# A change to a kernel

A Trainium2 kernel in raw Bass. Each change is traced through the code before it is run; then its result is given, and at the end why.

## The inputs

From the reference program:

~~~python
D_MODEL = 1024
BATCH = 1
SEQ = 256
DEPTH = 2
HEAD_DIM = 64
ATT_HEADS = D_MODEL // 128
ATT_WIDTH = ATT_HEADS * HEAD_DIM
DILATED_CONFIGS = ((128, 1), (512, 4), (2048, 16))
BLOCK = 128
ROPE_THETA = 10000.0
RWKV_HEAD = 64
RWKV_HEADS = D_MODEL // 128
RWKV_WIDTH = RWKV_HEADS * RWKV_HEAD
DECAY_LORA = 64
AAA_LORA = 64
GATE_LORA = 128
RWKV_COLS = 3 * RWKV_WIDTH + DECAY_LORA + AAA_LORA + GATE_LORA
GMLP_CHUNK = 128
GMLP_GROUPS = 8
GMLP_WIDTH = D_MODEL // 2
GMLP_GROUP_DIM = GMLP_WIDTH // GMLP_GROUPS
N_BRANCH = 3
IN_COLS = 3 * ATT_WIDTH + RWKV_COLS + 2 * GMLP_WIDTH + N_BRANCH * D_MODEL
D_FF = 2816
CONV_WIDTH = 3
RMS_EPS = 1e-6
LN_EPS = 1e-5
GN_EPS = 64e-5
N_HEADS = 8
KV_HEADS = 2
GROUP = N_HEADS // KV_HEADS
Q_DIM = N_HEADS * HEAD_DIM
KV_DIM = KV_HEADS * HEAD_DIM
WINDOW = 128
NUM_BUCKETS = 32
MAX_DISTANCE = 128
CONV_DIM = 512
CONV_WIDTH_2 = 31
N_BRANCHES = 2
GATE_DIM = N_BRANCHES * D_MODEL
PLE_DIM = 256
NEG_INF = -1e9
def setup_inputs(seed=0):
    out = dict(first_inputs(seed))
    for name, value in second_inputs(seed + 1).items():
        if name != "x":
            out[name + "_2"] = value
    return out
def setup_inputs(seed=0):
    import zlib
    import numpy as np
    out = dict(_drawn_inputs(seed))
    spreads = {}
    factors = {'norm_mix': 3.244,
     'rwkv_w_up': 8.0,
     'rwkv_a0': 8.0,
     'rwkv_k_k': 6.893,
     'rwkv_k_a': 5.451,
     'rwkv_gn_w': 8.0,
     'rwkv_gn_b': 8.0,
     'gmlp_ln_g': 8.0,
     'gmlp_ln_b': 8.0,
     'gmlp_b_s': 6.561,
     'ffn_conv_b': 8.0,
     'rel_bias_2': 8.0,
     'norm_ffn1_2': 5.476,
     'norm_mix_2': 6.201,
     'q_norm_2': 8.0,
     'k_norm_2': 8.0,
     'sink_2': 8.0,
     'conv_b_2': 12.279,
     'conv_ln_g_2': 20.535,
     'conv_ln_b_2': 20.197,
     'norm_ffn2_2': 6.141,
     'norm_pe_2': 64.0}
    for name, (base, spread) in spreads.items():
        noise = np.random.default_rng([zlib.crc32(name.encode()), seed]).standard_normal(out[name].shape)
        drawn = base * np.exp(spread * noise) if base else spread * noise
        out[name] = __import__('jax').numpy.asarray(drawn.astype(out[name].dtype))
    for name, factor in factors.items():
        out[name] = (out[name] * factor).astype(out[name].dtype)
    return out
~~~

## The kernel

This version passes the check below. Parts that the changes do not touch are left out, as marked.

~~~python
import math
from contextlib import ExitStack
import numpy as np
import concourse.bass as bass
from concourse import mybir
from concourse.alu_op_type import AluOpType as ALU
ACT = mybir.ActivationFunctionType
AX = mybir.AxisListType
F32 = mybir.dt.float32
F32R = mybir.dt.float32r
MUL, ADD, SUB, MAX, MIN = ALU.mult, ALU.add, ALU.subtract, ALU.max, ALU.min
S = 256
# ... lines 13 to 15 left out
KF = 22
# ... lines 17 to 93 left out
    half, exact = 16, 8
# ... lines 95 to 112 left out
        self.instruction, self.banks = instruction, banks
    def then_inc(self, sig, *names, frees=None):
        sig.n += sig.step
        for name in names:
            sig.at[name] = sig.n
        if frees is not None:
            self.banks.freed[frees] = (sig, names[0])
        if self.instruction is not None:
            self.instruction.then_inc(sig.handle, sig.step)
# ... lines 122 to 129 left out
        before, self.last[pool[n]] = self.last[pool[n]], use
# ... lines 131 to 137 left out
    def wait_ge(self, sig, name=None):
        if name is None:
            v = sig.n
        else:
            assert self.e is None or name in sig.at, name
            v = sig.at.get(name, 0)
        if v > self.seen.get(id(sig), 0):
            self.seen[id(sig)] = v
            if self.e is not None:
                self.e.wait_ge(sig.handle, v)
# ... lines 148 to 156 left out
    def tt(self, out, a, b, op):
        return self.done(lambda e: e.tensor_tensor(out, a, b, op))
# ... lines 159 to 183 left out
    def act(self, out, in_, f, bias=None, scale=1.0, acc=None):
        kw = {}
        if bias is not None:
            kw["bias"] = bias
        if acc is not None:
            kw["accum_out"] = acc
        return self.done(lambda e: e.activation(out, in_, f, scale=scale, **kw))
class Flow:
    def __init__(self, at_block, ada):
        self.n, self.at_block, self.sides, self.flags = 0, at_block, {}, set()
        self.mods = {(0, 0), (0, 1)}
        self.pause = self.slow = False
# ... lines 196 to 224 left out
    def finish(self, name):
# ... lines 226 to 231 left out
    def need(self, l, g):
        self.pause = False
        while (l, g) not in self.mods:
            next(self.ada)
def ada_order(f, step):
    for l in range(L):
        for m in range(0 if l else FIRST, 48):
            while f.pause:
                yield
            step(l, m)
# ... lines 242 to 248 stand in the diff
def rwkv_steps(l):
    s = [("mix",), ("square",), "next", "next", ("lora", 0), ("lora", 1), "next", ("length",), "next", ("decay",), ("gate",),
         "next", ("scan", 0), "next", ("scan", 1), "next", ("middle",), "next", ("powers",), "next", ("until", ("z", l, 5)), ("keys",), "next",
         ("rate",), ("tok", "V", 0), "next", ("scale",), ("tok", "V", 1), "next", ("receive",), ("tok", "B", 0), "next",
         ("bonus",), ("tok", "K", 0), "next", "next", "next", ("until", ("ln", l)), ("bonus sum",), "next", ("flag", ("prep", l))]
# ... lines 254 to 287 left out
def main_order():
    s = []
    for l in range(L):
        s += [("start1", l), ("z first", l)] if l else [("pause", True), ("start",)]
        for p in (6, 2, 3, 0, 1, 4, 5):
            s += [("z", l, p), ("flag", ("z", l, p))]
            if p == (3 if l else 0):
                s += [("rwkv", l), ("pause", True)]
        if l == 0:
            s += [("bias table",)]
        s += [("gmlp v", l), ("token norm", l), ("gmlp u", l, 0), ("gmlp u", l, 1), ("gate", l, 2, 0),
              ("until", ("ln", l)), ("spatial", l), ("gate", l, 2, 1), ("gmlp y", l), ("flag", ("gmlp", l)),
              ("pause", False), ("gate", l, 2, 2), ("gate", l, 2, 3), ("until", ("prep", l))]
# ... lines 301 to 308 stand in the diff
        s += [("f first", 1, l)] + [("f", 1, l, m) for m in range(KF + 2)] + [("f down", 1, l, p) for p in range(4)]
        s += [("mixer2", l), ("c", l, 0), ("c", l, 1), ("c", l, 2), ("conv2", l), ("c", l, 3), ("c last", l), ("rcol", l)]
        s += [("qkv", l, p) for p in range(3)] + [("v2", l), ("qk norm", l), ("attention2", l)]
        s += [("gate2", l, p) for p in range(8)] + [("gate2 last", l), ("finish", ("att2", l))]
        s += [("attn out", l, p) for p in range(4)] + [("finish", ("conv2", l))]
        s += [("conv out", l, p) for p in range(4)] + [("wo", l, p) for p in range(4)]
        s += [("f first", 2, l)] + [("f", 2, l, m) for m in range(KF + 2)] + [("f down", 2, l, p) for p in range(4)]
# ... lines 316 to 323 left out
def build(nc, T):
    ctx = ExitStack()
    order = []
    with ctx:
# ... lines 328 to 338 left out
        hw = place("h", 4096, F32R)
# ... lines 340 to 353 left out
        def alias(name, a, n, dt=F32R):
            return place(name, n * 256, dt, at=base + a * KB)
        def t256(ap, k):
            return ap[k] if isinstance(ap, list) else ap[:, k * 256:(k + 1) * 256]
# ... lines 358 to 369 left out
        def two(ap):
            return ap.rearrange("p (j t) -> p j t", j=2)
# ... lines 372 to 384 left out
        pe_main, v_main, a_main, g_main = (signal(f"{e}_main") for e in ("pe", "dve", "act", "pool"))
# ... lines 386 to 396 left out
            signal(f"dma_{n}", 16) for n in ("c_row", "par0", "par", "cst0", "cst1", "cst", "lora", "small", "bias2", "scr", "p", "p_out",
                                             "p_back", "out"))
        negw0, halfa0 = sml[:, 32:40], sml[:, 40:48]
        gsc, ghalf, omu = sml[:, 112:120], sml[:, 136:144], sml[:, 208:222]
        lora, wsT, lnb = un(45, 4), un(53, 4), un(61, 4)
        w3 = by_h(wsT, 8)
# ... lines 403 to 409 stand in the diff
        def shift1(l, k):
            return mod[:, l * 48 + k:l * 48 + k + 1]
        def shift2(l, k):
            return mod[:, l * 48 + 24 + k:l * 48 + 25 + k]
        def next_norm(kind, l):
            gfg = sml[:, 184:192]
            if kind == "wout":
                return ("n2", l), None, None, None
            if kind == "down":
                return (("n1", 1), None, None, None) if l == 0 else (("f1", 0), lambda k: gfg[:, k:k + 1], hh, hl)
            if kind == "f down 1":
                return ("mx", l), lambda k: P("norm_mix_2", l, k), hh, hl
            if kind == "wo":
                return ("f2", l), lambda k: P("norm_ffn2_2", l, k), hh, hl
            if kind == "f down 2":
                return ("pl", l), lambda k: P("norm_pe_2", l, k), ph, pl
            if kind == "ple" and l == 0:
                return ("f1", 1), lambda k: P("norm_ffn1_2", 1, k), hh, hl
# ... lines 428 to 480 left out
        PT2 = un(36, 8).rearrange("p (s a t) -> p s a t", s=4, a=2)
        mx2, nm2, rs2, es2 = sml[:, 144:152], sml[:, 152:160], sml[:, 160:168], sml[:, 168:176]
        cacc, cyc, cy2 = un(16, 4), un(20, 4), un(24, 4)
        diag = [un(61, 4)[:, i * 128:(i + 1) * 128] for i in range(8)]
        pf, pfh, pfl = un(49, 2), alias("pfh", 51, 2), alias("pfl", 57, 2)
        pp, ppq = [un(73, 8), un(97, 8)], un(81, 8)
# ... lines 487 to 492 stand in the diff
            pass
        def tensor_program(e):
            pe = Line(e, ps)
            def take(pool, use):
                before = ps.take(pool, use)
                if before in ps.freed:
# ... lines 499 to 532 left out
            def h_in(norm):
                return (lambda k: t256(hh, k), lambda k: t256(hl, k), lambda k: pe.wait_ge(v_main, ("h", norm, k)))
# ... lines 535 to 583 left out
            def ffn_in(i, l, ms, turns):
                outs = [(("f", i, l, m, j), j * FF + m * 128) for m in ms for j in range(2)]
                wide(f"w_ffn{i}_in_2", l, hw, outs, turns, ready=lambda k: pe.wait_ge(v_main, ("h", (f"f{i}", l), k)))
# ... lines 587 to 622 left out
            def rwkv(l):
# ... lines 624 to 646 left out
                def x(c):
# ... lines 648 to 658 left out
                    for g in range(2):
                        for m in range(4):
                            h = 2 * m + g
                            for t in range(2):
                                part = slice(64 * t, 64 * t + 64)
                                i = pe.mm(outs[g][part, m * 64:(m + 1) * 64], NK[:, h, part], VT[:, h * 64:(h + 1) * 64],
# ... lines 665 to 900 left out
            def ys(sig, name, h=ysh, low=ysl):
                return lambda k: t256(h, k), lambda k: t256(low, k), lambda k: pe.wait_ge(sig, name(k))
            def updates(kind, name, l, p, cols, x, ready, nk, together=False):
                uses = [(kind, l, 2 * p + j) for j in range(2)]
                outs = []
                turns = [(k, j) for k in range(nk) for j in range(2)] if together else [(k, j) for j in range(2) for k in range(nk)]
                for k, j in turns:
                    if k == 0:
                        outs.append(take(WIDE, uses[j]))
                    o = outs[j]
                    wh, wl, ends = tile([(name, l, k, cols[j])])
                    ready(k)
                    pe.mm(t256(o, 0), wl, t256(x, 2 * k), k == 0, False)
                    i = pe.mm(o, wh, t512(x, k), False, k == nk - 1)
                    names = ends + ([uses[j]] if k == nk - 1 else [])
                    if names:
                        i.then_inc(pe_main, *names)
                    if ends:
                        f.tick()
# ... lines 920 to 928 left out
            for item in ORDER:
                what, q = item[0], item[1:]
                if what in ("flag", "until", "finish", "pause", "slow"):
# ... lines 932 to 935 left out
                    elif what == "finish":
                        f.finish(q[0])
                    elif what == "pause":
                        f.pause = q[0]
                    else:
                        f.slow = q[0]
                elif what == "pause if":
                    f.pause = q[0] in f.mods
                elif what == "need":
                    f.need(*q)
# ... lines 946 to 959 left out
                elif what == "start1":
                    l = q[0]
                    f.need(l, 0)
                    f.need(l, 1)
# ... lines 964 to 975 left out
                elif what == "rwkv":
                    f.chain(item, rwkv_steps(q[0]), rwkv(q[0]))
# ... lines 978 to 1016 left out
                elif what == "branch0":
                    l, m = q
                    o = take(MAIN, item)
                    proj(o[:, 0:256], "w_in", l, ("c", I_GATE + m * 128), h_in(("n1", l)))
                    proj(o[:, 256:512], ("w_branch", 0), l, ("c", m * 128), ys(v_at, lambda k: ("att", l, k // 2)), 4, [item])
                elif what == "branch1":
                    l, p = q
                    pair(GEN, item, ("w_branch", 1), l, [("c", (2 * p + j) * 128) for j in range(2)],
# ... lines 1025 to 1031 stand in the diff
                    if l == 0:
                        p_proj(0, [0])
                    else:
                        flips(ONE, [0])
                    squares(("n2", l), ["sum", 6, 7])
                    if l == 0:
# ... lines 1038 to 1044 left out
                elif what == "up":
                    l, m = q
                    if 2 <= m < KF:
                        pair(WIDE, item, "ffn_w_up", l, [("c", m * 128), ("c", FF + m * 128)], h_in(("n2", l)))
                    if m == 12:
                        f.need(l, 5)
                    if l == L - 1 and 12 <= m < 15:
                        flips(ONE, [m - 7])
                elif what == "down":
                    l, p = q
                    updates(what, "ffn_w_down", l, p, [2 * p, 2 * p + 1], actw,
                            lambda k: pe.wait_ge(v_main, ("act", ("n2", l), k)), KF)
# ... lines 1057 to 1060 left out
                elif what == "f":
                    i, l, m = q
                    if 2 <= m < KF:
                        ffn_in(i, l, [m], [(k, n) for n in range(2) for k in range(KD)])
                elif what == "f down":
                    i, l, p = q
                    updates(f"f down {i}", f"w_ffn{i}_out_2", l, p, [2 * p, 2 * p + 1], actw,
                            lambda k: pe.wait_ge(v_main, ("act", (f"f{i}", l), k)), KF)
# ... lines 1069 to 1106 left out
                elif what == "wo":
                    l, p = q
                    updates(what, "w_o_2", l, p, [2 * p, 2 * p + 1],
mw,
# ... lines 1111 to 1120 left out
        def vector_program(e):
            v = Line(e, ps)
            def split(c):
                if PLAIN <= c < NBLK:
                    v.wait_ge(a_main, ("hi", c))
                    v.tt(lo[c % RAW][:, :], raw[c % RAW][:, :], hi[c % HL][:, :].bitcast(F32), SUB).then_inc(v_main, ("lo", c))
# ... lines 1127 to 1147 left out
            def start_low(k):
                v.wait_ge(a_main, ("h", ("n1", 0), k))
                v.tt(t256(hl, k), t256(ht, k), t256(hh, k).bitcast(F32), SUB).then_inc(v_main, ("h", ("n1", 0), k))
# ... lines 1151 to 1160 left out
            def normed(norm, l, shift, beside=()):
# ... lines 1162 to 1164 left out
                for k in range(8):
# ... lines 1166 to 1169 left out
                    v.stt(t256(hl, k), t256(ht, k), shift(l, k), t256(hh, k).bitcast(F32), ADD, SUB).then_inc(
# ... lines 1171 to 1180 left out
            def x_update(kind, l, m, o, use):
                norm, g, h, hl_ = next_norm(kind, l)
                x = t256(xT, m)
                for n, part in enumerate(o):
                    if n:
                        v.wait_ge(v_main, ("x part", norm, m))
                    last = n == len(o) - 1
                    v.stt(x, part, out_scale(kind, l, m), x, MUL, ADD).then_inc(
                        v_main, ("x" if last else "x part", norm, m), frees=use if last else None)
                if kind != "ple":
                    x_low(kind, l, m)
            def x_low(kind, l, m):
                norm, g, h, hl_ = next_norm(kind, l)
                x = t256(xT, m)
                if g:
                    v.wait_ge(a_main, ("h", norm, m))
                    v.wait_ge(v_main, ("x", norm, m))
                    v.stt(t256(hl_, m), x, g(m), t256(h, m).bitcast(F32), MUL, SUB).then_inc(v_main, ("h", norm, m))
                if norm and 2 <= m <= SUMMED + 1:
                    add_square(norm, m - 1)
            def add_square(norm, m):
                v.wait_ge(a_main, ("sq", norm, m))
                if m > 1:
                    v.wait_ge(v_main, ("sq part", norm, m - 1))
                v.tt(t256(sqb, 0), t256(sqb, 0), t256(sqb, m), ADD).then_inc(
                    v_main, ("sq part", norm, m), *([("sq sum", norm)] if m == SUMMED else []))
                if norm == ("f1", 0):
                    if m > 1:
                        v.wait_ge(v_main, ("fsq part", m - 1))
                    v.tt(t256(ht, 0), t256(ht, 0), t256(ht, m), ADD).then_inc(
                        v_main, ("fsq part", m), *(["fsq sum"] if m == SUMMED else []))
            def updates(kind, l, p, nk):
                both = p == 0 and kind in ("wout", "wo")
                for m in (2 * p, 2 * p + 1):
                    use = (kind, l, m)
                    f.tiles(nk if not both else 2 * nk * (1 - m))
                    v.wait_ge(pe_main, use)
                    x_update(kind, l, m, [t256(ps(use), 0), t256(ps(use), 1)], use)
            def rwkv(l):
                def step(what, *q):
# ... lines 1221 to 1248 left out
                    elif what == "middle":
                        v.wait_ge(v_rw, ("scan", l, 7))
                        v.tt(q8(Ep), q8(Lc), mid.broadcast_to([128, 8, 128]), SUB).then_inc(v_rw, ("middle", l))
# ... lines 1252 to 1337 left out
                    elif what == "centre":
                        for half in range(2):
# ... lines 1340 to 1342 left out
                            v.tt(yc[:, sl], Yt[:, sl], ps(use), SUB).then_inc(v_rw, use, frees=use)
# ... lines 1344 to 1364 left out
                    elif what == "ys1":
                        for half in range(2):
                            sl = slice(half * 512, (half + 1) * 512)
                            v.wait_ge(a_rw, ("ys1", l, half))
                            v.tt(y1l[:, sl], yc[:, sl], y1h[:, sl].bitcast(F32), SUB).then_inc(v_rw, ("ys1", l, half))
# ... lines 1370 to 1393 left out
            def attention1(l):
                def step(what, p):
# ... lines 1396 to 1415 left out
                    elif what == "out":
# ... lines 1417 to 1419 left out
                        v.tt(ysl[:, sl], ps(use), ysh[:, sl].bitcast(F32), SUB).then_inc(v_at, use, frees=use)
                return step
            def attention2(l):
                def step(what, p):
# ... lines 1424 to 1446 left out
                    elif what == "out":
# ... lines 1448 to 1450 left out
                        v.tt(ysl[:, sl], ps(use), ysh[:, sl].bitcast(F32), SUB).then_inc(v_at, use, frees=use)
                return step
            def conv2(l):
                def w(m, j):
                    return P("conv_w_2", l, j * 4 + m)
                def step(what, *q):
# ... lines 1457 to 1491 left out
                    elif what == "split":
                        for half in range(2):
                            sl = slice(half * 512, (half + 1) * 512)
                            v.wait_ge(a_cv, ("split", l, half))
                            v.tt(ycl[:, sl], cy2[:, sl], ych[:, sl].bitcast(F32), SUB).then_inc(v_cv, ("split", l, half))
                return step
            def rope(l, p):
# ... lines 1499 to 1501 left out
                v.tt(two(o), two(o), bc(C("cos"), 1, [128, 2, 256]), MUL).then_inc(v_main, ("cos", l, p))
                v.wait_ge(v_main, ("cos", l, p))
                v.wait_ge(g_main, ("sin", l, p))
                v.tt(o, o, s, ADD).then_inc(v_main, ("qk", l, p))
            def p_low(l):
                v.wait_ge(a_main, ("p", l))
# ... lines 1508 to 1515 stand in the diff
            for half in range(2):
                sh = sqb[:, half * 1024:(half + 1) * 1024]
                v.wait_ge(a_main, ("start sq", half))
                v.tt(sh[:, 0:512], sh[:, 0:512], sh[:, 512:1024], ADD).then_inc(v_main, ("start pairs", half))
                v.wait_ge(v_main, ("start pairs", half))
                v.tt(sh[:, 0:256], sh[:, 0:256], sh[:, 256:512], ADD).then_inc(v_main, ("start sum", half))
            v.wait_ge(d_par0, "par0")
            late = None
            for item in ORDER:
                what, q = item[0], item[1:]
                if what in ("flag", "until", "finish", "pause", "slow"):
# ... lines 1527 to 1530 left out
                    elif what == "finish":
                        f.finish(q[0])
                    elif what == "pause":
                        f.pause = q[0]
                    else:
                        f.slow = q[0]
                elif what == "pause if":
                    f.pause = q[0] in f.mods
                elif what == "need":
                    f.need(*q)
                elif what == "start":
                    start()
                elif what == "start1":
                    l = q[0]
                    norm = ("n1", l)
                    f.need(l, 0)
                    f.need(l, 1)
# ... lines 1548 to 1572 left out
                elif what == "rwkv":
                    f.chain(item, rwkv_steps(q[0]), rwkv(q[0]))
# ... lines 1575 to 1599 left out
                elif what == "gmlp y":
                    l = q[0]
                    v.wait_ge(a_main, ("ys2", l))
                    v.tt(ysl[:, :], u, ysh[:, :].bitcast(F32), SUB).then_inc(v_main, ("ys2", l))
# ... lines 1604 to 1610 left out
                elif what == "branch2":
                    l, p = q
                    f.tiles(8)
                    mg = merged[:, p * 512:(p + 1) * 512]
                    v.wait_ge(pe_main, item)
                    v.wait_ge(a_main, ("gate", l, 2, p))
                    v.stt(mg, mg, 1.0, ps(item), ADD, MUL).then_inc(v_main, item, frees=item)
                elif what == "branch0":
                    l, m = q
                    f.tiles(12)
                    th, mg = thr[m % 2], t256(merged, m)
# ... lines 1622 to 1624 left out
                    v.tt(mg, mg, th, ADD).then_inc(v_main, item)
                elif what == "branch1":
                    l, p = q
                    f.tiles(8)
                    sl = slice(p * 512, (p + 1) * 512)
                    v.wait_ge(pe_main, item)
# ... lines 1631 to 1641 stand in the diff
                    v.ts(ghalf, mod[:, l * 48 + 16:l * 48 + 24], 0.5, None, MUL).then_inc(v_main, ("ghalf", l))
                    v.wait_ge(v_main, ("ghalf", l))
                elif what == "wout":
                    if q == (0, 1):
                        p_low(0)
                    updates(what, q[0], q[1], KD)
# ... lines 1648 to 1669 left out
                elif what == "up":
                    l, m = q
                    if 2 <= m < KF:
# ... lines 1673 to 1681 left out
                    if m < KF:
                        x, pd = ftmp[m % 4], pads[m % 3]
                        def w(j):
                            return P("ffn_conv_w", l, j * KF + m)
# ... lines 1686 to 1693 left out
                    if m == 12:
                        f.need(l, 5)
                elif what == "down":
# ... lines 1697 to 1704 left out
                    updates(what, l, p, KF)
                elif what == "f":
                    i, l, m = q
                    nid = (f"f{i}", l)
                    if 2 <= m < KF:
# ... lines 1710 to 1718 left out
                    if m < KF:
# ... lines 1720 to 1725 left out
                        v.tt(two(ftmp2[m % 4]), two(ftmp2[m % 4]), bc(rt, 1, [128, 2, 256]), MUL).then_inc(v_main, item)
# ... lines 1727 to 1730 left out
                elif what == "f down":
# ... lines 1732 to 1734 left out
                    updates(f"f down {i}", l, p, KF)
                elif what == "c" or what == "c last":
                    l = q[0]
                    if what == "c":
# ... lines 1739 to 1744 left out
                        v.tt(two(gated[m % 2]), two(ps(item)), bc(var_t, 1, [128, 2, 256]), MUL).then_inc(
# ... lines 1746 to 1773 left out
                elif what == "gate2":
# ... lines 1775 to 1778 left out
                    v.tt(two(dst), two(ps(item)), bc(var_t, 1, [128, 2, 256]), MUL).then_inc(v_main, item, frees=item)
                elif what == "attn out":
# ... lines 1781 to 1785 left out
                    v.stt(merged[:, sl], gA[:, sl], 1.0, ps(item), ADD, MUL).then_inc(v_main, item, frees=item)
                elif what == "conv out":
# ... lines 1788 to 1793 left out
                    mg = merged[:, p * 512:(p + 1) * 512]
                    v.wait_ge(v_main, ("conv out gated", l, p))
                    v.tt(mg, mg, gc, ADD).then_inc(v_main, item)
                    for m in (2 * p - 2, 2 * p - 1) if p else ():
                        merge("m2", l, m, mh, ml)
                    for m in (6, 7) if p == 3 else ():
                        merge("m2", l, m, mh, ml)
                elif what == "wo":
                    updates(what, q[0], q[1], KD)
# ... lines 1803 to 1819 left out
        def scalar_program(e):
            a = Line(e, ps)
            def split(b):
                if PLAIN <= b < NBLK:
# ... lines 1824 to 1826 left out
                    a.act(hi[b % HL][:, :], raw[b % RAW][:, :], ACT.Copy).then_inc(a_main, ("hi", b))
# ... lines 1828 to 1840 left out
            def start_x(k):
# ... lines 1842 to 1846 left out
                a.act(t256(hh, k), t256(ht, k), ACT.Copy).then_inc(a_main, ("h", norm, k))
            def normed(norm, l, shift, beside=()):
                for k in range(8):
                    a.wait_ge(v_main, ("hx", norm, k))
                    a.act(t256(hh, k), t256(ht, k), ACT.Identity, bias=shift(l, k)).then_inc(a_main, ("h", norm, k))
                    if k in beside:
                        f.tiles(8)
            def p_proj(l):
                for m in range(4):
                    use = ("p proj", l, m)
                    a.wait_ge(pe_main, use)
                    a.act(t512(pp[l], m), ps(use), ACT.Copy).then_inc(a_main, use, frees=use)
            def flips(heads):
                for h in heads:
                    a.wait_ge(pe_main, ("bias2", h))
                    a.act(bias2[:, h, :, :].rearrange("p T s -> p (T s)"), ps(("bias2", h)), ACT.Copy).then_inc(
                        a_main, ("bias2", h), frees=("bias2", h))
            def p_high(l):
# ... lines 1865 to 1867 left out
                a.act(pfh[:, :], pf, ACT.Copy).then_inc(a_main, ("p", l))
# ... lines 1869 to 1876 left out
            def updates(kind, l, p, nk):
                if p == 0:
                    a.table()
                both = p == 0 and kind in ("wout", "wo")
                for m in (2 * p, 2 * p + 1):
                    f.tiles(nk if not both else 2 * nk * (1 - m))
                    x_update(kind, l, m)
            def rwkv(l):
                def step(what, *q):
# ... lines 1886 to 1917 left out
                    elif what == "gate":
                        for half in range(2):
                            use = ("g", l, half)
                            a.wait_ge(pe_rw, use)
                            a.act(gb[:, half * 512:(half + 1) * 512], ps(use), ACT.Copy).then_inc(a_rw, use, frees=use)
# ... lines 1923 to 1938 left out
                    elif what == "tok":
# ... lines 1940 to 1942 left out
                        a.act(tok_of[name][1][:, c * 512:(c + 1) * 512], ps(use), ACT.Copy).then_inc(a_rw, use, frees=use)
                    elif what == "x":
                        c = q[0]
                        for g in range(2):
                            use = ("x", l, c, g)
                            a.wait_ge(pe_rw, use)
                            a.act(Xm.rearrange("p (m f i) -> p f m i", m=4, f=2)[:, g, :, :], q4(ps(use)[:, 0:256]),
                                  ACT.Copy).then_inc(a_rw, use, frees=use)
                    elif what == "inv0":
                        c = q[0]
                        a.wait_ge(pe_rw, ("inv0", l, c))
                        for g in range(2):
                            use = ("inv0", l, c, g)
                            a.act(Ym[:, g:8:2, :], by_h(ps(use)[:, 0:256], 4), ACT.Copy).then_inc(
                                a_rw, ("Y0 half", l, c) if g == 0 else ("Y0", l, c), frees=use)
                    elif what == "level":
# ... lines 1959 to 1961 left out
                        for g in range(2):
                            use = ("ZT", l, c, lev, g)
                            a.act(dst[:, g:8:2, :], by_h(ps(use)[:, 0:4 * w], 4), ACT.Copy).then_inc(
                                a_rw, ("ZT half", l, c, lev + 1) if g == 0 else ("ZT", l, c, lev + 1), frees=use)
                    elif what in ("u1", "u2"):
# ... lines 1967 to 1969 left out
                        a.act(Um[rows, :], ps(use)[rows, :], ACT.Copy).then_inc(a_rw, use, frees=use)
                    elif what == "y":
# ... lines 1972 to 1974 left out
                        a.act(Yt.rearrange("p (m c t) -> p m c t", m=4, c=2)[:, :, c, :], q4(ps(use)), ACT.Copy).then_inc(
# ... lines 1976 to 1997 left out
                    elif what == "ys1":
                        for half in range(2):
                            sl = slice(half * 512, (half + 1) * 512)
                            a.wait_ge(v_rw, ("out", l, half))
                            a.act(y1h[:, sl], yc[:, sl], ACT.Copy).then_inc(a_rw, ("ys1", l, half))
# ... lines 2003 to 2015 left out
            def attention1(l):
                def step(what, p):
# ... lines 2018 to 2025 left out
                    elif what == "turn":
                        for s in range(3):
                            use = ("turn", l, p, s)
                            a.wait_ge(pe_at, use)
                            a.act(PT1[:, :, 128 * s:128 * (s + 1)], by_h(ps(use), 4), ACT.Copy).then_inc(a_at, use, frees=use)
                    elif what == "out":
# ... lines 2032 to 2034 left out
                        a.act(ysh[:, p * 512:(p + 1) * 512], ps(use), ACT.Copy).then_inc(a_at, use)
                return step
            def attention2(l):
                def step(what, p):
# ... lines 2039 to 2050 left out
                    elif what == "turn":
                        for s in range(4):
                            use = ("turn2", l, p, s)
                            a.wait_ge(pe_at, use)
                            a.act(PT2[:, s, :, :].rearrange("p a t -> p (a t)"), ps(use), ACT.Copy).then_inc(a_at, use, frees=use)
                    elif what == "out":
                        use = ("att2", l, p)
                        a.wait_ge(pe_at, use)
                        a.act(ysh[:, p * 512:(p + 1) * 512], ps(use), ACT.Copy).then_inc(a_at, use)
                return step
            def conv2(l):
                built = [0]
                def step(what, *q):
# ... lines 2064 to 2083 left out
                    elif what == "silu":
                        a.wait_ge(v_cv, ("cnorm", l))
                        for half in range(2):
# ... lines 2087 to 2091 left out
                            a.act(ych[:, sl], cy2[:, sl], ACT.Copy).then_inc(a_cv, ("split", l, half))
                return step
            conv_taps = [(m, j) for pr in (0, 2) for m in (pr, pr + 1) for j in range(CV, CW)]
            def merge(name, l, m, h):
                a.act(t256(h, m), t256(merged, m), ACT.Copy).then_inc(a_main, (name, l, m))
            def ffn_shares(item):
# ... lines 2098 to 2100 left out
                for j in range(2):
                    use = (*item, j)
                    a.wait_ge(pe_main, use)
                    a.act(t256(ftmp2[m % 4], j), t256(ps(use), 1), ACT.Copy).then_inc(a_main, ("share", *use))
            def ffn_halves(nid, m, x, sig_name):
                a.wait_ge(v_main, sig_name)
                a.act(t256(acth, m), x, ACT.Copy).then_inc(a_main, ("act", nid, m))
            a.wait_ge(d_crow, "c row")
            a.act(crow[0:1, :], crow[0:1, :], ACT.Silu).then_inc(a_main, "c act")
            for half in range(2):
# ... lines 2111 to 2115 left out
                a.act(crow[:, half * 512:(half + 1) * 512], ps(use), ACT.Copy, scale=1024.0).then_inc(
# ... lines 2117 to 2120 left out
            for item in ORDER:
                what, q = item[0], item[1:]
                if what in ("flag", "until", "finish", "pause", "slow"):
# ... lines 2124 to 2127 left out
                    elif what == "finish":
                        f.finish(q[0])
                    elif what == "pause":
                        f.pause = q[0]
                    else:
                        f.slow = q[0]
                elif what == "pause if":
                    f.pause = q[0] in f.mods
                elif what == "need":
                    f.need(*q)
# ... lines 2138 to 2143 left out
                elif what == "start1":
                    l = q[0]
                    norm = ("n1", l)
                    f.need(l, 0)
                    f.need(l, 1)
# ... lines 2149 to 2169 left out
                elif what == "rwkv":
                    f.chain(item, rwkv_steps(q[0]), rwkv(q[0]))
                elif what == "token norm":
                    f.chain(item, LN_STEPS + [("flag", ("ln", q[0]))], token_norm(q[0]))
                elif what in ("gmlp v", "v"):
                    l = q[0]
                    f.tiles(32)
                    for c in range(2):
                        a.wait_ge(pe_main, (what, l, c))
                        dst = vtk if what == "gmlp v" else Vt1
                        a.act(dst[:, c * 512:(c + 1) * 512], ps((what, l, c)),
                              ACT.Gelu_apprx_tanh if what == "gmlp v" else ACT.Copy).then_inc(
# ... lines 2182 to 2187 left out
                elif what == "gate":
                    l, n, p = q
                    f.tiles(16)
                    dst = merged if n == 2 else gr
# ... lines 2192 to 2201 left out
                elif what == "gmlp y":
                    l = q[0]
                    a.wait_ge(v_main, ("spatial", l, 1))
                    a.act(ysh[:, :], u, ACT.Copy).then_inc(a_main, ("ys2", l))
                elif what == "qk":
# ... lines 2207 to 2214 left out
                    a.act(o, ps(item), ACT.Copy).then_inc(a_main)
                    for r in (0, 32, 64, 96):
                        a.act(s[r:r + 32, :], ps(item)[r ^ 32:(r ^ 32) + 32, :], ACT.Copy).then_inc(
# ... lines 2218 to 2221 left out
                    f.tiles(8)
                elif what == "branch0":
                    l, m = q
                    f.tiles(12)
                    a.wait_ge(pe_main, item)
                    if m >= 2:
# ... lines 2228 to 2241 stand in the diff
                    updates(what, q[0], q[1], KD)
                elif what == "norm2":
                    l = q[0]
                    factor(("n2", l))
                    a.wait_ge(v_ad, ("mod", l, 39))
                    normed(("n2", l), l, shift2, () if l else (3, 6))
# ... lines 2248 to 2264 left out
                elif what == "up":
                    l, m = q
                    if 2 <= m < KF:
# ... lines 2268 to 2275 left out
                    if m < KF:
# ... lines 2277 to 2280 left out
                        a.act(pads[m % 3][:, 2:258], ps(item)[:, 0:256], ACT.Copy).then_inc(a_main, ("pad", l, m))
                        late = m
                    if m == 12:
                        f.need(l, 5)
                    if l == L - 1 and 12 <= m < 15:
                        flips([m - 7])
                elif what == "down":
# ... lines 2288 to 2292 left out
                    updates(what, l, p, KF)
                elif what == "f":
                    i, l, m = q
                    nid = (f"f{i}", l)
                    if 2 <= m < KF:
# ... lines 2298 to 2302 left out
                    if m < KF:
# ... lines 2304 to 2309 left out
                elif what == "f down":
                    updates(f"f down {q[0]}", q[1], q[2], KF)
# ... lines 2312 to 2324 left out
                elif what == "rcol":
                    a.wait_ge(pe_main, item)
                    a.act(rcol, adab[:, 0:2], ACT.Copy).then_inc(a_main, item, frees=item)
# ... lines 2328 to 2364 left out
                elif what == "conv out":
                    l, p = q
                    f.tiles(8)
                    for m in (2 * p - 2, 2 * p - 1) if p else ():
                        a.wait_ge(v_main, ("conv out", l, m // 2))
                        merge("m2", l, m, mh)
                    for m in (6, 7) if p == 3 else ():
                        a.wait_ge(v_main, ("conv out", l, 3))
                        merge("m2", l, m, mh)
                elif what == "wo":
                    updates(what, q[0], q[1], KD)
# ... lines 2376 to 2387 left out
        def pool_program(e):
# ... lines 2389 to 2392 left out
            for item in ORDER:
                what, q = item[0], item[1:]
                if what in ("flag", "until", "finish", "pause", "slow"):
# ... lines 2396 to 2399 left out
                    elif what == "finish":
                        f.finish(q[0])
                    elif what == "pause":
                        f.pause = q[0]
                    else:
                        f.slow = q[0]
                elif what == "pause if":
                    f.pause = q[0] in f.mods
                elif what == "need":
                    f.need(*q)
                elif what == "start":
                    f.tiles(64)
                elif what == "start1":
                    l = q[0]
                    f.need(l, 0)
                    f.need(l, 1)
# ... lines 2416 to 2422 left out
                elif what == "rwkv":
# ... lines 2424 to 2428 left out
                elif what == "qk":
# ... lines 2430 to 2433 left out
                    g.tt(two(s), two(s), bc(C("sin"), 1, [128, 2, 256]), MUL).then_inc(g_main, ("sin", l, p))
                elif what == "attention1":
                    f.chain(("att1", q[0]), att1_steps(q[0]), nothing, True)
                elif what in ("branch2", "branch1", "attn out", "conv out", "v2"):
                    f.tiles(8)
                elif what == "branch0":
# ... lines 2440 to 2447 left out
                elif what == "up":
                    l, m = q
                    f.tiles(16 if 2 <= m < KF else 0)
                    if m == 12:
                        f.need(l, 5)
                elif what in ("down", "f down"):
                    f.tiles(2 * KF)
                elif what == "f":
                    f.tiles(16 if 2 <= q[2] < KF else 0)
# ... lines 2457 to 2470 left out
        def sync_program(e):
# ... lines 2472 to 2491 left out
            def load_bias(h):
                if h == 0:
                    s.wait_ge(v_rw, ("ys1", L - 1, 1))
                    s.wait_ge(pe_main, ("branch0", L - 1, 7))
# ... lines 2496 to 2511 left out
            for item in ORDER:
                what, q = item[0], item[1:]
                if what in ("flag", "until", "finish", "pause", "slow"):
# ... lines 2515 to 2518 left out
                    elif what == "finish":
                        f.finish(q[0])
                    elif what == "pause":
                        f.pause = q[0]
                    else:
                        f.slow = q[0]
                elif what == "pause if":
                    f.pause = q[0] in f.mods
                elif what == "need":
                    f.need(*q)
# ... lines 2529 to 2535 left out
                elif what == "start1":
                    l = q[0]
                    f.need(l, 0)
                    f.need(l, 1)
# ... lines 2540 to 2558 left out
                elif what == "rwkv":
# ... lines 2560 to 2573 left out
                elif what in ("branch2", "branch1", "attn out", "conv out", "v2"):
                    f.tiles(8)
                elif what == "branch0":
# ... lines 2577 to 2579 left out
                elif what == "up":
                    l, m = q
                    f.tiles(16 if 2 <= m < KF else 0)
                    if m == 12:
                        f.need(l, 5)
                elif what in ("down", "f down"):
                    f.tiles(2 * KF)
                elif what == "f":
                    f.tiles(16 if 2 <= q[2] < KF else 0)
# ... lines 2589 to 2602 left out
                if item == ("branch1", 0, 3):
# ... lines 2604 to 2703 left out
~~~

## The check

Each version is built for the chip and then run in the instruction-level simulator with its race detector on. The run must end, and the outputs must be finite and agree with the reference within bounds. A version can fail by a data race, a semaphore race, a deadlock, NaN or inf, wrong values, a read of memory that it has not written, or a refusal by the build. The simulator fills memory that was never written with NaN and refuses most reads of bytes that still belong to an earlier tile.

## Change 1, to the kernel above

~~~diff
--- before.py
+++ after.py
@@ -242,7 +242,7 @@
             if m % 8 == 7:
                 f.mods.add((l, m // 8))
             yield
-            if l or m >= 40 or m % 2:
+            if l or m >= 40:
                 yield
             if f.slow:
                 yield
@@ -301,8 +301,10 @@
         s += [("qk", l, p) for p in range(4)] + [("v", l), ("attention1", l)]
         s += [("branch2", l, p) for p in range(4)] + [("flag", ("ys free", l)), ("until", ("qk free", l))]
         s += [("gate", l, 1, p) for p in range(4)] + [("finish", ("att1", l))]
-        s += [("branch0", l, m) for m in range(8)] + [("finish", ("rwkv", l)), ("pause if", (l, 2))]
-        s += [("branch1", l, p) for p in range(4)] + [("pause", False), ("need", l, 2), ("out half", l), ("pause if", (l, 4))]
+        s += [("branch0", l, 0), ("branch0", l, 1), ("branch0", l, 2), ("finish", ("rwkv", l)), ("pause if", (l, 4))]
+        s += [("branch1", l, 0), ("branch0", l, 3), ("merge", l, 0), ("branch0", l, 4), ("branch1", l, 1), ("branch0", l, 5),
+              ("merge", l, 1), ("branch0", l, 6), ("branch1", l, 2), ("branch0", l, 7), ("merge", l, 2), ("branch1", l, 3)]
+        s += [("need", l, 2), ("out half", l), ("merge", l, 3), ("pause if", (l, 4))]
         s += [("wout", l, p) for p in range(4)] + [("need", l, 3), ("need", l, 4), ("norm2", l), ("slow", True)]
         s += [("up first", l)] + [("up", l, m) for m in range(KF + 2)] + [("down", l, p) for p in range(4)]
     for l in range(L):
@@ -403,7 +405,7 @@
         sqb, ht = un(65, 8), un(89, 8)
         ysh, ysl = alias("ysh", 81, 4), alias("ysl", 85, 4)
         y1h, y1l, ych, ycl = alias("y1h", 29, 4), alias("y1l", 33, 4), alias("ych", 65, 4), alias("ycl", 69, 4)
-        actw, mw = alias("act", 0, 2 * KF), alias("m", 0, 16)
+        actw, mw, mgw = alias("act", 0, 2 * KF), alias("m", 0, 16), alias("mg", 8, 16)
         (hh, hl), (acth, actl), (mh, ml) = halves(hw, 8), halves(actw, KF), halves(mw, 8)
         ph, pl = alias("ph", 73, 8), alias("pl", 89, 8)
         merged = un(97, 8)
@@ -487,6 +489,8 @@
         ptmp = [un(99, 1), un(100, 1)]
         def v4(ap):
             return ap.rearrange("p (m T) -> p m T", m=4)
+        def h_pair(p, part):
+            return mgw[:, p * 1024:(p + 1) * 1024].rearrange("p (j a t) -> p j a t", j=2, a=2)[:, :, part, :]
         def start_block(b):
             return ar[:, (FIRST - 1 - b) * CB:(FIRST - b) * CB]
         def nothing(*_):
@@ -1025,7 +1029,7 @@
                          ys(v_rw, lambda k: ("ys1", l, k // 2), y1h, y1l), 4)
                 elif what == "wout":
                     l, p = q
-                    updates(what, "w_out", l, p, [2 * p, 2 * p + 1], hw, lambda k: pe.wait_ge(v_main, ("h", ("merged", l), k)),
+                    updates(what, "w_out", l, p, [2 * p, 2 * p + 1], mgw, lambda k: pe.wait_ge(v_main, ("h", ("merged", l), k)),
                             KD, p == 0)
                 elif what == "norm2":
                     l = q[0]
@@ -1508,8 +1512,7 @@
                 v.tt(pfl[:, :], pf, pfh[:, :].bitcast(F32), SUB).then_inc(v_main, ("p", l))
             def merge(name, l, m, h, low):
                 v.wait_ge(a_main, (name, l, m))
-                v.tt(t256(low, m), t256(merged, m), t256(h, m).bitcast(F32), SUB).then_inc(
-                    v_main, ("h", ("merged", l), m) if name == "m1" else (name, l, m))
+                v.tt(t256(low, m), t256(merged, m), t256(h, m).bitcast(F32), SUB).then_inc(v_main, (name, l, m))
             def ffn_halves(nid, m, x):
                 v.wait_ge(a_main, ("act", nid, m))
                 v.tt(t256(actl, m), x, t256(acth, m).bitcast(F32), SUB).then_inc(v_main, ("act", nid, m))
@@ -1631,11 +1634,14 @@
                     v.wait_ge(a_main, ("gate", l, 1, p))
                     v.stt(gr[:, sl], gr[:, sl], 1.0, ps(item), ADD, MUL).then_inc(v_main, ("b1", l, p), frees=item)
                     v.wait_ge(v_main, ("b1", l, p))
+                    v.wait_ge(v_main, ("branch0", l, 2 * p + 1))
                     v.tt(merged[:, sl], merged[:, sl], gr[:, sl], ADD).then_inc(v_main, item)
-                    for m in (2 * p - 2, 2 * p - 1) if p else ():
-                        merge("m1", l, m, hh, hl)
-                    for m in (6, 7) if p == 3 else ():
-                        merge("m1", l, m, hh, hl)
+                elif what == "merge":
+                    l, p = q
+                    high, low = (h_pair(p, part) for part in range(2))
+                    v.wait_ge(a_main, ("m1", l, p))
+                    v.tt(low, two(merged[:, p * 512:(p + 1) * 512]), high.bitcast(F32), SUB).then_inc(
+                        v_main, ("h", ("merged", l), 2 * p), ("h", ("merged", l), 2 * p + 1))
                 elif what == "out half":
                     l = q[0]
                     v.wait_ge(v_ad, ("mod", l, 23))
@@ -2228,14 +2234,11 @@
                         a.wait_ge(v_main, ("branch0", l, m - 2))
                     a.act(thr[m % 2], ps(item)[:, 0:256], ACT.Tanh, scale=0.5).then_inc(a_main, item)
                 elif what == "branch1":
-                    l, p = q
                     f.tiles(8)
-                    for m in (2 * p - 2, 2 * p - 1) if p else ():
-                        a.wait_ge(v_main, ("branch1", l, m // 2))
-                        merge("m1", l, m, hh)
-                    for m in (6, 7) if p == 3 else ():
-                        a.wait_ge(v_main, ("branch1", l, 3))
-                        merge("m1", l, m, hh)
+                elif what == "merge":
+                    l, p = q
+                    a.wait_ge(v_main, ("branch1", l, p))
+                    a.act(h_pair(p, 0), two(merged[:, p * 512:(p + 1) * 512]), ACT.Copy).then_inc(a_main, ("m1", l, p))
                 elif what == "wout":
                     if q == (0, 1):
                         p_high(0)
~~~

### Trace

1. The hunks in order.
 - Ada generator: the odd-`m` extra yield goes.
 - `main_order`: branch0 and branch1 interleave, `("merge", l, p)` items appear, and the pause items change.
 - New alias `mgw` at arena 8, 16 KB.
 - New view `h_pair`.
 - PE `wout` reads `mgw` instead of `hw`.
 - Vector `merge` helper loses its "m1" name case.
 - Vector branch1 gains a wait on branch0 and loses the per-chunk merges. A "merge" item subtracts into the low half.
 - Scalar branch1 keeps only `f.tiles(8)`, and a "merge" item copies the high half.

2. Ada pacing. The generator takes one yield less for odd `m` below 40 in layer 0. Could engines disagree on the interleaving? `ada_order` is common code, and the printed engine programs walk one `ORDER` with matching tile counts (branch0 12, branch1 8). PE, vector and scalar therefore advance the generator alike. Sooner ada steps only make the modulation results available earlier. This closes on the shared walk.

3. Pause state. The old line cleared the pause after branch1 with `("pause", False)`, and the new list has none there. Could the generator spin for ever? `need` begins with `self.pause = False`, and `("need", l, 2)` follows the last branch1. `("pause if", (l, 4))` may set it again, but `("need", l, 3)` clears it once more. Between them `while f.pause: yield` gives control back each time, so no engine waits on it. Closed.

4. Layout of `mgw`. `alias` takes n*256 elements, so 16 gives 4096 columns, 16 KB, at arena bytes 8 to 24 KB. `h_pair(p, part)` takes 1024 columns at p*1024 and splits them j=2, a=2, t=256.
 - p=0, j=0: high at 0, low at 256.
 - p=0, j=1: high at 512, low at 768.
 - p=3, j=1: high at 3584, low at 3840, ending at 4096.
 PE reads `t256(x, 2 * k)`, column 512k, as high and `t512(x, k)`, columns 512k to 512k+511, as both. Chunk k = 2p+j matches: k=7 gives 3584. Every byte that PE reads is written by one of the eight halves.

5. Shapes and operands. `two(merged[:, p*512:(p+1)*512])` is [128,2,256], and `h_pair` is [128,2,256] with step 512 in the middle dimension. All are SBUF, start at partition 0 and step along the free dimension only. Scalar Copy writes F32R, as the earlier `merge` did. Vector reads high through a bitcast of equal width and writes low as F32R. Legal for both engines.

6. Does branch1 add into a chunk before branch0 has? Branch1 p touches chunks 2p and 2p+1.
 - Branch1 0 comes after branch0 0, 1, 2.
 - Branch1 1 comes after branch0 3 and 4, and needs 2 and 3.
 - Branch1 2 comes after 5 and 6, and needs 4 and 5.
 - Branch1 3 comes after 7, and needs 6 and 7.
 Vector program order alone would not make the read-after-write safe; the Trainium skill's Vector page says DRAIN does not. `v.wait_ge(v_main, ("b1", l, p))` just before it covers it, since the cumulative value of `v_main` there counts branch0 2p+1 and branch0 2p too; the new `v.wait_ge(v_main, ("branch0", l, 2 * p + 1))` asks for a lower value and adds nothing.

7. Merge ordering. Scalar waits `("branch1", l, p)`, whose increment sits on the final add into merged, and then writes high and increments `("m1", l, p)`. Vector waits for that, subtracts, and increments once under two names. `then_inc` gives both names the same `sig.n`, so PE waits for k=2p and k=2p+1 at one value. Scalar's high write precedes vector's increment, so PE has both halves.

8. Is there a cycle? In the middle trip, scalar runs branch1 1 (tiles only), branch0 5 (waits vector branch0 3), merge 1 (waits vector branch1 1). Vector runs branch1 1, branch0 5 (waits scalar's tanh 5), merge 1 (waits m1 1). Scalar's tanh 5 precedes its merge 1, and vector's branch1 1 precedes its branch0 5. In the last trip, vector and scalar reach merge 3 after `out half`, and vector's wait there is for mod 23. `need(l, 2)` has already driven ada through m=23. PE's `wout` with p=0 walks k to 7, so it waits for merge 3, which waits on nothing in `wout`. No cycle appears.

9. PSUM. Branch0 takes MAIN and branch1 GEN through `take`, which waits for the bank's previous use recorded in `ps.freed`. Vector frees in the same item order, so interleaving forms no cycle. Whether MAIN and GEN share banks is left out; the bookkeeping follows the bank's last use either way.

10. Why a new buffer? `branch0` still reads `hh` and `hl` through `h_in(("n1", l))` for m=4 to 7 while merges 0 and 1 run. Writing `hw` there would race. `mgw` lies outside `hw`, which has its own `place`, so this closes. `norm2` later writes `hh` after all x updates, hence after `wout` and every branch0.

11. Who else holds arena 8 to 24 KB in that interval? `y1h` and `y1l` are at 29 to 37, `ysh` and `ysl` at 81 to 89, merged at 97 to 105, sqb at 65 to 73, ht at 89 to 97, pf at 49 and pp[0] at 73. None overlaps. `cacc` and `cyc` at 16 to 24, `mw` at 0 to 16 and `actw` at 0 to 44 belong to other phases. Rwkv buffers are dead: branch1 p=0 waits on `ys1`, the end of that chain, and the first mgw write waits on branch1. The homes of `gr` and `thr` are left out; `gr` is live through branch1 3, so an overlap there would be a fault.

12. Bytes after use. `up` writes act chunks over 8 to 24. They need the n2 normalisation, which needs x from all of `wout`, whose matmuls have then read `mgw`. For layer 1, the layer 0 act reads by `down` end before x updates that feed n1. The bias staging load waits on `ys1` and branch0 7 only. Its destination is left out, but heads 5 to 7 are read beside `up` m=12 to 14, when act chunks already cover most of 8 to 24, so it cannot sensibly live there.

13. Unhandled items. Pool and sync show no "merge" branch, nor does PE. Their printed dispatch is an if/elif chain; a trailing else is not printed. "merge" uses no tiles on scalar or vector, so tile counts stay equal.

14. Weighing. The riskiest new access is scalar's early write of `mgw` while branch0 still runs. The wait on `("branch1", l, p)` and the separate address range close it as far as printed lines show. What remains is the unprinted placement of `gr` and `thr`. The forecast is a pass.

Verdict before the run: it passes the check (chance of passing: 77 in 100).

### Result

The version passed the check.

## Why change 1 passed

A near version failed with a data race:

~~~text
RaceCondition: Single-core race (core 0)
WRITE(h_71) without proper synchronization with prior op READ(h_71) which is PE instruction #1915, but this WRITE is only synchronized with PE instructions through #1913.
Prior Instruction I-2208 :  PE Matmult out=[dt.float32@bank1_set:[[512, 128], [1, 256]]] in=[dt.float32r@h_71_set:[[4096, 128], [1, 256]], dt.float32r@hi1_57_set:[[1024, 128], [1, 128]]] start_tensor_calc=False stop_tensor_calc=False tile_size=(128, 128) tile_position=(0, 0) 
[cut]
~~~

From that version to this one:

~~~diff
--- before.py
+++ after.py
@@ -406,5 +406,5 @@
         ysh, ysl = alias("ysh", 81, 4), alias("ysl", 85, 4)
         y1h, y1l, ych, ycl = alias("y1h", 29, 4), alias("y1l", 33, 4), alias("ych", 65, 4), alias("ycl", 69, 4)
-        actw, mw = alias("act", 0, 2 * KF), alias("m", 0, 16)
+        actw, mw, mgw = alias("act", 0, 2 * KF), alias("m", 0, 16), alias("mg", 8, 16)
         (hh, hl), (acth, actl), (mh, ml) = halves(hw, 8), halves(actw, KF), halves(mw, 8)
         ph, pl = alias("ph", 73, 8), alias("pl", 89, 8)
@@ -491,5 +491,5 @@
             return ap.rearrange("p (m T) -> p m T", m=4)
         def h_pair(p, part):
-            return hw[:, p * 1024:(p + 1) * 1024].rearrange("p (j a t) -> p j a t", j=2, a=2)[:, :, part, :]
+            return mgw[:, p * 1024:(p + 1) * 1024].rearrange("p (j a t) -> p j a t", j=2, a=2)[:, :, part, :]
         def start_block(b):
             return ar[:, (FIRST - 1 - b) * CB:(FIRST - b) * CB]
@@ -1030,5 +1030,5 @@
                 elif what == "wout":
                     l, p = q
-                    updates(what, "w_out", l, p, [2 * p, 2 * p + 1], hw, lambda k: pe.wait_ge(v_main, ("h", ("merged", l), k)),
+                    updates(what, "w_out", l, p, [2 * p, 2 * p + 1], mgw, lambda k: pe.wait_ge(v_main, ("h", ("merged", l), k)),
                             KD, p == 0)
                 elif what == "norm2":
~~~

The place that could most easily break is the interleaving. `("merge", l, 0)` now comes before branch0 4, and `proj(o[:, 0:256], "w_in", l, ("c", I_GATE + m * 128), h_in(("n1", l)))` makes every branch0 read `hh` and `hl` on PE. In the old order all eight branch0 items stood before branch1, and each branch1 merge followed a wait on branch work that came after those reads, so writing `hh` and `hl` was safe.

The near version kept `h_pair` on `hw`. Its message shows a WRITE of h_71 against a PE Matmult reading h_71, ordered only through PE instruction #1913 while the read is #1915. The matmul writes 256 columns of bank1 at accumulation step "start_tensor_calc=False", which fits a gate projection of a branch0; the message does not name the writer, so likely it is a merge's high or low half.

Here `h_pair` slices `mgw`, from `alias("mg", 8, 16)`, and `wout` reads `mgw`, so the merges write a tensor that branch0's matmuls do not read. Inside merged, `v.wait_ge(v_main, ("b1", l, p))` orders the two additions, since vector's branch0 2p+1 already counts in its value of `v_main`. The rule, that an overwrite must be ordered after the last read, comes from the message.

On a chip. No chip run of this version is shown, and a pass in the simulator leaves that open.

The trace in hindsight. The forecast was right. Step 10 decided it, naming the race that the near version hit; steps 6 and 7 close the merge chain.

Step 11 says "Rwkv buffers are dead: branch1 p=0 waits on `ys1`". That wait is PE's, `ys(v_rw, lambda k: ("ys1", l, k // 2), y1h, y1l)`; k runs to 3, so it reaches half 1 and the statement holds.

Step 12 says the bias load waits on "`ys1` and branch0 7 only"; these are the two printed, and further lines are left out. Its "cannot sensibly live there" was a guess.

Steps 9, 11, 12 and 13 rested on left-out lines: bank pools, the homes of `gr` and `thr`, the bias destination, the final else. The pass settles these for the simulator.

To carry over. When items are reordered so that a buffer's overwrite moves ahead of some of its readers, list each reader still to come, and check that the write is ordered after it or goes to bytes that nothing live uses.
